# A change to a kernel

A Trainium2 kernel in raw Bass. Each change is traced through the code before it is run; then its result is given, and at the end why.

## The inputs

From the reference program:

~~~python
D_MODEL = 1024
BATCH = 1
SEQ = 256
DEPTH = 2
CHUNK = 64
N_A_LAYERS = DEPTH // 2
N_B_LAYERS = DEPTH - N_A_LAYERS
MIX_WIDTH = D_MODEL
MEM_TOKENS = 256
MEM_HEADS = 4
MEM_WIDTH = D_MODEL // 4
MEM_HEAD_DIM = MEM_WIDTH // MEM_HEADS
A_WIDTH = MIX_WIDTH - MEM_WIDTH
A_HEADS = 4
A_HEAD_DIM = A_WIDTH // A_HEADS
A_CONV = 4
B_HEAD_DIM = 64
B_HEADS = A_WIDTH // B_HEAD_DIM
B_WIDTH = B_HEADS * B_HEAD_DIM
BAND_CHUNKS = 9
BAND = BAND_CHUNKS * CHUNK
KV_PAD = BAND - CHUNK
MAX_REL = 128
REL_SIZE = MAX_REL + CHUNK
D_FF = ((8 * D_MODEL // 3 + 127) // 128) * 128
FFN_CONV = 3
A_IN = 4 * A_WIDTH + 2 * A_HEADS + MEM_WIDTH
B_IN = B_WIDTH + MEM_WIDTH
EPS = 1e-6
D_FF_2 = 2816
N_NORMS = 6
HEAD_DIM = 64
CONV_CH = 512
CONV_K = 31
SWA_HQ = 8
SWA_HKV = 2
SWA_G = SWA_HQ // SWA_HKV
WINDOW = 128
BLK = 128
FOX_H = 16
AB_IN = 2 * CONV_CH + SWA_HQ * HEAD_DIM + 2 * SWA_HKV * HEAD_DIM
AB_OUT = CONV_CH + SWA_HQ * HEAD_DIM
FOX_IN = 3 * FOX_H * HEAD_DIM + FOX_H
NEG = -1e30
def setup_inputs(seed=0):
    out = dict(first_inputs(seed))
    for name, value in second_inputs(seed + 1).items():
        if name != "x":
            out[name + "_2"] = value
    return out
def setup_inputs(seed=0):
    import zlib
    import numpy as np
    out = dict(_drawn_inputs(seed))
    spreads = {}
    factors = {'a_conv_b': 5.126, 'ffn_conv_b': 3.146, 'conv_ln_b_2': 3.628}
    for name, (base, spread) in spreads.items():
        noise = np.random.default_rng([zlib.crc32(name.encode()), seed]).standard_normal(out[name].shape)
        drawn = base * np.exp(spread * noise) if base else spread * noise
        out[name] = __import__('jax').numpy.asarray(drawn.astype(out[name].dtype))
    for name, factor in factors.items():
        out[name] = (out[name] * factor).astype(out[name].dtype)
    return out
~~~

## The kernel

This version passes the check below. Parts that the changes do not touch are left out, as marked.

~~~python
from contextlib import ExitStack
import concourse.bass as bass
from concourse import mybir
F32 = mybir.dt.float32
F32R = mybir.dt.float32r
BF16 = mybir.dt.bfloat16
ALU = mybir.AluOpType
ACT = mybir.ActivationFunctionType
AXX = mybir.AxisListType.X
P = 128
D = 1024
NCH = D // P
SEQ = 256
NTB = SEQ // P
HALF = 512
RING = 10
SLOTE = 1056
# ... lines 18 to 23 left out
A_WIDTH = 768
A_HEADS = 4
A_DH = A_WIDTH // A_HEADS
ACH = A_WIDTH // P
VA = A_DH + 1
DH = 64
B_HEADS = 12
REL = 192
CHUNK = 64
MEM_HEADS = 4
# ... lines 34 to 41 left out
CAUSAL = 3 * P
GATES = 2 * A_HEADS
# ... lines 44 to 53 stand in the diff
    GROUPS[("ffn", f)] = (FFN_AT[f], 4, 512)
def gate_slots(f, s):
    return FFN_AT[f] + 4 + 6 * (s - 1)
def down_slots(f, s):
# ... lines 58 to 74 stand in the diff
POST = 4
FINAL = EV[1]
FREED = {}
def count_releases():
    n = 0
    for name in ORDER:
# ... lines 81 to 85 left out
        if name[0] == "ffn":
            for s in range(1, STEPS):
                for part in range(2):
                    t = gate_slots(name[1], s) + 2 * part
# ... lines 90 to 100 stand in the diff
            [down_slots(name, s) + k for s in range(STEPS) for k in range(2)]
        for t in slots[:-1]:
# ... lines 103 to 112 left out
C_MIX, C_FFN, C_KV, C_FINAL, C_ACW, C_ACB, C_AHG = 0, 16, 32, 40, 48, 96, 108
C_NG2, C_LNG, C_LNB = 128, 224, 228
# ... lines 115 to 123 stand in the diff
    while left:
        n = min(left, P - at % P)
        out.append((at // P, at % P, n))
        at, left = at + n, left - n
    return out
# ... lines 129 to 139 stand in the diff
    return [(0, 256), (256, 512)] if kind.startswith("mem") else [(0, P), (P, CAUSAL)]
def build(nc, x, mem, norm_mix_g, norm_ffn_g, a_w_in, a_gate_b, a_conv_w, a_conv_b, a_head_g, a_w_out,
          kv_norm_g, w_kv, b_w_in, b_rel_bias, b_w_out, mem_w_kv, ffn_w_up, ffn_conv_w, ffn_conv_b,
# ... lines 143 to 146 left out
    with ctx:
# ... lines 148 to 152 left out
        with nc.sbuf_tensor("raw", [P, RING, SLOTE], F32) as raw:
# ... lines 154 to 156 left out
        act_parts = sb("act_parts", [P, 2, NCH, SEQ], F32R)
        with nc.sbuf_tensor("tk", [P, NTB, HALF], F32) as tk:
            pass
        hid_even = sb("hid_even", [P, 2, 2, SEQ], F32R)
        hid_odd = sb("hid_odd", [P, 2, 2, SEQ], F32R)
        rstd = sb("rstd", [P, SEQ])
        with nc.sbuf_tensor("post_g", [P, D], F32) as post_g:
            pass
        mem_out = sb("mem_out", [P, 2, MCH, SEQ], F32R)
        qk = sb("qk", [P, 16, SEQ])
# ... lines 167 to 173 left out
        ident = sb("ident", [P, P])
        mean_c = sb("mean_c", [P, P])
        turn8 = sb("turn8", [P, P])
# ... lines 177 to 196 left out
        rx = sb("rx", [P, NTB])
# ... lines 198 to 200 left out
        with nc.sbuf_tensor("rowf", [FOX_H, 2, CAUSAL], F32R) as rowf:
            pass
        misc = sb("misc", [P, 4 * CAUSAL])
        with nc.sbuf_tensor("aux", [P, B_HEADS * CAUSAL], F32) as aux:
# ... lines 205 to 214 left out
        relb = aux[:, :].rearrange("p (h k) -> p h k", h=B_HEADS)
# ... lines 216 to 226 left out
        qm = qk[:, 14:16, :]
        sqv = tk[:, :, :].rearrange("p b (c t) -> p (b c) t", c=2)
        rstd_c = qk[:, 5, :]
        def diag(j):
            if j < 16:
                return qk[:, 8 + j // 2, j % 2 * P:(j % 2 + 1) * P]
            if j < 30:
                at = (j - 16) // 7 * D + P + (j - 16) % 7 * P
# ... lines 235 to 245 left out
        def act_part(part, c, b):
            return act_parts[:, part, c, b * P:(b + 1) * P]
# ... lines 248 to 251 left out
        rstd2 = rstd[:, :].rearrange("p (a t) -> p a t", a=1).to_broadcast([P, 2, SEQ])
        def hid_whole(s, part):
            return (hid_odd if s % 2 else hid_even)[:, part, :, :]
        def hid_part(s, b, part):
            return hid_whole(s, part)[:, :, b * P:(b + 1) * P]
# ... lines 257 to 263 stand in the diff
            return 4 * NARROW if t in NARROW_SLOTS else 2 * HALF
        two = [ctx.enter_context(nc.psum_tensor(f"two{j}", [P, 1024], F32)) for j in range(4)]
        bank = [two[j // 2][:, j % 2 * 512:(j % 2 + 1) * 512] for j in range(8)]
        acc = [[bank[0], bank[1]], [bank[2], bank[3]]]
# ... lines 268 to 272 left out
        place, before = {}, {}
        for phase, ways in WAYS.items():
# ... lines 275 to 278 left out
        landed = [sem(f"landed{r}") for r in range(RING)]
        hi_done = sem("hi_done")
        lo_done = sem("lo_done")
        w_tm = sem("w_tm")
        w_dn = sem("w_dn")
        pj_full = [sem(f"pj_full{b}") for b in range(NTB)]
        pj_free = [sem(f"pj_free{b}") for b in range(NTB)]
        t_full = [sem(f"t_full{b}") for b in range(NTB)]
        t_free = [sem(f"t_free{b}") for b in range(NTB)]
        acc_full = sem("acc_full")
        xt_full = sem("xt_full")
        ah = sem("ah")
        al = sem("al")
# ... lines 292 to 302 left out
        fp_full = sem("fp_full")
        fp_taken = sem("fp_taken")
        rstd_ps = sem("rstd_ps")
# ... lines 306 to 338 left out
        h_olo = sem("h_olo")
# ... lines 340 to 386 left out
        def cols(c0, c=0, n=1):
            return par[:, c0 + c:c0 + c + n]
        @block.sync
        def _(sp):
            def slot_free(t):
                if t < RING:
                    return
                kind, n = FREED[t - RING]
                sp.wait_ge({"tm": w_tm, "pj": pj_full[1], "gu": gu_full, "fp": fp_full, "dn": w_dn, "acc": acc_full}[kind], n)
            def by_rows(w):
                return w.rearrange("(k p) n -> p k n", p=P)
            def group(name, w, n0):
                a, ns, n = GROUPS[name]
                k, v = NCH // ns, by_rows(w)
                for i in range(ns):
                    slot_free(a + i)
                    sp.dma_start(raw[:, (a + i) % RING, 0:k * n].rearrange("p (k n) -> p k n", k=k),
                                 v[:, i * k:(i + 1) * k, n0:n0 + n]).then_inc(landed[(a + i) % RING], 16)
# ... lines 405 to 448 left out
            def load_relb():
                sp.wait_ge(acc_full, 4 * EV["a"] + 4)
                sp.wait_ge(tab_out, 16)
                sp.dma_start(relb[:, :, 0:P],
                             bass.AP(tensor=tab_dram.tensor, offset=P, ap=[[1, P], [512, B_HEADS], [1, P]])).then_inc(relb_in, 16)
# ... lines 454 to 463 stand in the diff
            for name, n0 in (("ABG", 512), ("ABU", 0), ("ABQ", 1024), ("ABK", 1536)):
                group(name, ab_w_in_2[0], n0)
            out_rows("swa", ab_w_out_2[0])
            def swap_keys():
                for b in range(NTB):
                    sp.wait_ge(t_free[b], TI["ABK"] + 1)
                sp.dma_start(kswap[0:64, :], qk[64:128, 4, :]).then_inc(kswap_in, 16)
                sp.dma_start(kswap[64:128, :], qk[0:64, 4, :]).then_inc(kswap_in, 16)
            swap_keys()
            ffn(3, ffn_w_gate_2[0, 1], 0, ffn_w_up_2[0, 1], 0, ffn_w_down_2[0, 1])
# ... lines 474 to 488 stand in the diff
                for half in range(2):
                    sp.wait_ge(x_upd, 4 * EV[5] + 2 * b + half + 1)
                    sp.dma_start(out[0, b * P:(b + 1) * P, half * HALF:(half + 1) * HALF],
                                 x_tok[:, b, half * HALF:(half + 1) * HALF]).then_inc(stored, 16)
            sp.wait_ge(stored, 16 * 4)
        @block.gpsimd
        def _(pool):
# ... lines 496 to 545 left out
            for h in range(A_HEADS):
                pool.wait_ge(ml_e, h + 1)
                ev = e_sb[:, h % 2, :].rearrange("p (a k) -> p a k", a=3)[:, 0:3:2, :]
                nc.gpsimd.affine_select(out=ev, in_=ev, compare_op=ALU.is_ge, fill=0.0, base=0,
# ... lines 550 to 563 stand in the diff
                    pool.wait_ge(h_max, PAIR0["swa"] + n - 1)
                for half in range(2):
                    slope = 2.0 ** (-8.0 * (2 * n + half + 1) / SWA_HQ)
                    nc.gpsimd.tensor_scalar(swab[:, n % 2, half * CAUSAL:(half + 1) * CAUSAL], dist[:, :],
                                            -slope * DH ** 0.5, None, ALU.mult).then_inc(swab_ready, 1)
# ... lines 569 to 587 left out
        def _(act):
            split = [0]
            def splits(upto):
                while split[0] <= min(upto, SLOTS - 1):
                    t = split[0]
                    act.wait_ge(landed[t % RING], LANDED[t])
                    n = slot_size(t)
                    nc.scalar.copy(w_hi[:, t % RING, 0:n], raw[:, t % RING, 0:n]).then_inc(hi_done, 1)
                    split[0] += 1
# ... lines 597 to 621 left out
            def normed_hi(key, b):
                idx, inst, ni, col = NORMS[key]
                for half in range(2):
                    act.wait_ge(xt_full, 4 * idx + 2 * b + half + 1)
                    for c in range(4 * half, 4 * half + 4):
                        nc.scalar.activation(act_part(0, c, b), acc[b][half][:, c % 4 * P:(c % 4 + 1) * P], ACT.Copy,
                                             scale=cols(col, c)).then_inc(ah, 1)
# ... lines 629 to 646 left out
            def rx_ready(key, b):
                act.wait_ge(rx_done, 2 * NORMS[key][2] + b + 1)
            def whole(name, b):
                act.wait_ge(pj_full[b], GI[name] + 1)
# ... lines 651 to 701 left out
            def to_tk(name, key, b, n=HALF, at=0):
                whole(name, b)
                rx_ready(key, b)
                return nc.scalar.activation(tk[:, b, 0:n], pj[b][:, at:at + n], ACT.Copy, scale=rx[:, b:b + 1])
            def to_values(b, at, lo, n):
                return nc.scalar.activation(vtok[:, b, at:at + n], pj[b][:, lo:lo + n], ACT.Copy, scale=rx[:, b:b + 1])
            def turned(name, dst, b, n):
                act.wait_ge(t_full[b], TI[name] + 1)
                nc.scalar.copy(dst, tb[b][:, 0:n * P].rearrange("p (k t) -> p k t", k=n)).then_inc(t_free[b], 1)
# ... lines 711 to 726 left out
            def pt_copy(phase, n):
                kind, _, _ = PAIRS[phase][n]
                g, w = PAIR0[phase] + n, width(kind)
                act.wait_ge(h_pt, g + 1)
                if g >= 2:
                    act.wait_ge(h_o, g - 1)
                nc.scalar.copy(pt_sb[:, g % 2, :].rearrange("p (a n) -> p a n", a=2)[:, :, 0:w],
                               place[g][:, :].rearrange("p (a n) -> p a n", a=2)[:, :, 0:w]).then_inc(h_ptc, 1)
            def o_hi(phase, n):
                g, (kind, _, c) = PAIR0[phase] + n, PAIRS[phase][n]
                act.wait_ge(h_o, g + 1)
                nc.scalar.copy(out_whole(kind, c, 0), place[g][:, 0:SEQ]).then_inc(h_ohi, 1)
# ... lines 739 to 816 left out
            exps("a_mem", 0)
# ... lines 818 to 824 left out
            exps("a_mem", 1)
# ... lines 826 to 873 left out
            for b in range(NTB):
                for c in range(ACH):
                    if c % 4 == 0:
                        act.wait_ge(ml_t, 2 * b + c // 4 + 1)
                    nc.scalar.activation(act_part(0, c, b), hm_turned(b, c), ACT.Copy, scale=cols(C_AHG, c)).then_inc(ml_yhi, 1)
            splits(45)
# ... lines 880 to 907 stand in the diff
            arrive(EV[1], 2, ACT.Silu)
            ffn(2, False)
# ... lines 910 to 975 left out
                exps("fox", 2 * m)
# ... lines 977 to 979 left out
                exps("fox", 2 * m + 1)
# ... lines 981 to 993 left out
        def _(dve):
            chain = [0]
            split = [0]
            def step(ins):
                chain[0] += 1
                ins.then_inc(dve_step, 1)
                dve.wait_ge(dve_step, chain[0])
            def splits(upto):
                while split[0] <= min(upto, SLOTS - 1):
                    t = split[0]
                    dve.wait_ge(hi_done, t + 1)
                    r, n = t % RING, slot_size(t)
                    nc.vector.tensor_tensor(w_lo[:, r, 0:n], raw[:, r, 0:n], w_hi[:, r, 0:n], ALU.subtract).then_inc(lo_done, 1)
                    split[0] += 1
# ... lines 1008 to 1010 left out
            def rx_ready(key, b):
                dve.wait_ge(rx_done, 2 * NORMS[key][2] + b + 1)
            def normed_lo(key, b):
                idx, inst, ni, col = NORMS[key]
                for half in range(2):
                    dve.wait_ge(ah, 16 * inst + 8 * b + 4 * half + 4)
                    for c in range(4 * half, 4 * half + 4):
                        nc.vector.scalar_tensor_tensor(out=act_part(1, c, b), in0=acc[b][half][:, c % 4 * P:(c % 4 + 1) * P],
                                                       scalar=cols(col, c), in1=act_part(0, c, b), op0=ALU.mult,
                                                       op1=ALU.subtract).then_inc(al, 1)
# ... lines 1021 to 1130 left out
            def turned(name, dst, b, at, n):
                dve.wait_ge(t_full[b], TI[name] + 1)
                return nc.vector.tensor_copy(dst[:, :, b * P:(b + 1) * P],
                                             tb[b][:, at * P:(at + n) * P].rearrange("p (k t) -> p k t", k=n))
# ... lines 1135 to 1181 left out
            def o_lo(phase, n):
                g, (kind, _, c) = PAIR0[phase] + n, PAIRS[phase][n]
                dve.wait_ge(h_ohi, g + 1)
                nc.vector.tensor_tensor(out_whole(kind, c, 1), place[g][:, 0:SEQ], out_whole(kind, c, 0), ALU.subtract).then_inc(h_olo, 1)
# ... lines 1186 to 1348 left out
            for b in range(NTB):
                for c in range(ACH):
                    if c % 4 == 0:
                        dve.wait_ge(ml_yhi, ACH * b + min(c + 4, ACH))
                    nc.vector.scalar_tensor_tensor(out=act_part(1, c, b), in0=hm_turned(b, c), scalar=cols(C_AHG, c),
                                                   in1=act_part(0, c, b), op0=ALU.mult, op1=ALU.subtract).then_inc(ml_ylo, 1)
            splits(45)
# ... lines 1356 to 1378 stand in the diff
            arrive(EV[1], 2)
            ffn(2, False)
            arrive(EV[2], "swa")
            def take_u(b):
                dve.wait_ge(pj_full[b], GI["ABU"] + 1)
# ... lines 1384 to 1387 left out
            def tap(c, j):
                src = apad[:, c, j:j + SEQ]
# ... lines 1390 to 1446 left out
            def f_sums():
                dve.wait_ge(gates_c, 2)
                nc.vector.tensor_scalar(c_sb[:, :, :], st[:, 64:64 + NTB * FOX_H].rearrange("p (b h) -> p b h", b=2), DH ** 0.5,
                                        None, ALU.mult).then_inc(gates_a, 1)
            def f_rows():
                dve.wait_ge(gates_t, 2)
                nc.vector.tensor_copy(pick[:, :], ident[0:FOX_H, 0:FOX_H])
                step(nc.vector.tensor_scalar(rowc[:, :], st[0:FOX_H, SEQ:2 * SEQ], -1.0, None, ALU.mult))
                nc.vector.tensor_copy(rowf[:, 0, 0:P], rowc[:, 0:P])
# ... lines 1456 to 1465 stand in the diff
            take_fvb(0)
            splits(430)
# ... lines 1468 to 1470 left out
            sigmoid_end(2, FOX_H, 0)
            splits(432)
# ... lines 1473 to 1481 stand in the diff
                    o_lo("fox", 2 * m - 2)
                splits(t + 6)
                scores("fox", 2 * m)
                if m:
# ... lines 1486 to 1499 stand in the diff
            arrive(EV["fox"], 5)
            ffn(5, False)
# ... lines 1502 to 1504 left out
        def _(pe):
            def mm(dst, a, w, start, stop):
                return nc.tensor.matmul(dst, a, w, start=start, stop=stop, skip_group_check=True)
            def slot_ready(t):
                pe.wait_ge(lo_done, t + 1)
            def whole_slot(t, k):
                n = slot_size(t) // k
                return [w[:, t % RING, 0:k * n].rearrange("p (k n) -> p k n", k=k) for w in (w_hi, w_lo)]
            def project(name, b):
# ... lines 1514 to 1517 left out
                for k in range(NCH):
# ... lines 1519 to 1521 left out
                    hi, lo = whole_slot(t, per)
# ... lines 1523 to 1549 left out
            def turn(name, b, n, src=None):
                pe.wait_ge(pj_free[b], GI[name] + 1)
                if TI[name]:
                    pe.wait_ge(t_free[b], TI[name])
                src = tk[:, b, :] if src is None else src
                for c in range(n):
                    ins = nc.tensor.transpose(tb[b][:, c * P:(c + 1) * P], src[:, c * P:(c + 1) * P], ident[:, :])
                ins.then_inc(t_full[b], 1)
            def turn_x(key, b):
                idx = NORMS[key][0]
                for half in range(2):
# ... lines 1561 to 1565 left out
                        pe.wait_ge(x_upd, 4 * (idx - 2) + 2 * b + half + 1)
                    for c in range(4):
# ... lines 1568 to 1579 stand in the diff
                def gate_or_up(s, part):
                    n, dst = later(f, s), gate_up(s, part)
                    if s >= 3:
                        pe.wait_ge(ff_hid if part else ff_raw, n - 2)
                    elif s == 2:
                        pe.wait_ge(t_free[part], TI[("ffn", f)] + 1)
                    else:
                        pe.wait_ge(pj_free[part], GI[("ffn", f)] + 1)
                    for i in range(2):
                        t = gate_slots(f, s) + 2 * part + i
                        slot_ready(t)
                        hi, lo = whole_slot(t, 4)
# ... lines 1592 to 1599 left out
                def down(s, b):
# ... lines 1601 to 1606 left out
                    for half in range(2):
                        for k in range(2):
                            t = down_slots(f, s) + k
                            slot_ready(t)
                            hi, lo = whole_slot(t, 2)
# ... lines 1612 to 1616 left out
                            if end:
                                ins.then_inc(acc_full, 1)
                            elif b and half:
                                ins.then_inc(w_dn, 1)
# ... lines 1621 to 1627 stand in the diff
                gate_or_up(1, 1)
                for s in range(1, LAST):
# ... lines 1630 to 1637 left out
            def out_chunk(phase, ready, i, b):
                first, order, _ = OUT[phase]
                c, t = order[i], first + i
# ... lines 1641 to 1647 stand in the diff
                    mm(acc[b][half], a_hi, hi[:, half, :], i == 0, False)
                    mm(acc[b][half], a_hi, lo[:, half, :], False, False)
                    ins = mm(acc[b][half], a_lo, hi[:, half, :], False, end)
                    if end:
                        ins.then_inc(acc_full, 1)
                if b and not end:
                    ins.then_inc(w_dn, 1)
            def project_out(phase, ready, between=None):
# ... lines 1656 to 1682 left out
            def scores(phase, n):
                kind, h0, _ = PAIRS[phase][n]
                g = PAIR0[phase] + n
                if before[g]:
                    pe.wait_ge(h_olo, before[g])
                for half in range(2):
                    h = h0 + half
                    q, k = head_qk(kind, h)
                    dst = place[g][:, half * 512:(half + 1) * 512]
                    if kind == "fox":
# ... lines 1693 to 1704 stand in the diff
                g = PAIR0[phase] + n
                pe.wait_ge(h_p, g + 1)
# ... lines 1707 to 1713 left out
            def values(phase, n):
# ... lines 1715 to 1717 left out
                for half in range(2):
                    dst = place[g][DH * half:DH * (half + 1), :]
                    pt = pt_sb[:, g % 2, half * 512:(half + 1) * 512]
                    nc.tensor.matmul(dst[:, 0:SEQ], head_v(kind, h0 + half, 0), pt[:, 0:SEQ], start=True, stop=False,
                                     skip_group_check=True)
# ... lines 1723 to 1726 left out
            def attention(phase, between=None):
# ... lines 1728 to 1742 left out
            def all_taken(name, last_turn):
                for b in range(NTB):
                    pe.wait_ge(pj_free[b], GI[name] + 1)
                    pe.wait_ge(t_free[b], TI[last_turn] + 1)
# ... lines 1747 to 1860 left out
            def a_ready(c, b):
                if c < ACH:
# ... lines 1863 to 1906 stand in the diff
                    ins = nc.tensor.matmul(bank[i][:, 0:SEQ], diag(j), apad[:, PE_CHUNKS[i], j:j + SEQ], start=j == 0,
                                           stop=j == CONV_K - 1, skip_group_check=True)
# ... lines 1909 to 1951 left out
            def swa_ready(c, b):
                if c < CCH:
                    pe.wait_ge(cv_lo, c + 1)
                else:
                    pe.wait_ge(h_olo, PAIR0["swa"] + c - CCH + 1)
# ... lines 1957 to 1959 left out
            def f_turn():
                pe.wait_ge(gates_a, 2)
# ... lines 1962 to 1991 stand in the diff
            project("FVA", 1)
            fox_part(0, 0, 0)
# ... lines 1994 to 2055 left out
~~~

## The check

Each version is built for the chip and then run in the instruction-level simulator with its race detector on. The run must end, and the outputs must be finite and agree with the reference within bounds. A version can fail by a data race, a semaphore race, a deadlock, NaN or inf, wrong values, a read of memory that it has not written, or a refusal by the build. The simulator fills memory that was never written with NaN and refuses most reads of bytes that still belong to an earlier tile. The race detector takes semaphore waits and drains, with what follows from them, as order. Queue order serves between TensorE's matmuls and transposes, except in the row-tile case below; on another engine it does not order a compute instruction's write after an earlier compute instruction's read, whatever the distance. It also counts as data races, when nothing orders them, two engines on one PSUM bank and 32-partition quadrant, reads included; two matmuls from different row tiles of one tiling mode into one bank and quadrant; and two Pool instructions in which different Q7 cores both read or both write the same 16 partitions, the cores being counted from each operand's start partition. A wait on an engine's compute instruction covers its earlier compute instructions. Most reads of SBUF or PSUM bytes last written under another tensor's name are refused, padding included.

## Change 1, to the kernel above

~~~diff
--- before.py
+++ after.py
@@ -44,10 +44,11 @@
 NARROW = 264
 GROUPS = {"M0": (0, 4, 512), "M1": (4, 4, 512), "GQ": (8, 2, NARROW), "VO0": (10, 4, 512), "VO1": (14, 4, 512),
           "QK0": (18, 4, 512), "QK1": (22, 4, 512), "QK2": (26, 4, 512), "VO2": (30, 4, 512),
-          "KV0": (108, 4, 512), "KV1": (112, 4, 512), "KV2": (116, 4, 512), "BIN0": (120, 4, 512), "BIN1": (124, 4, 512),
+          "VA": (108, 4, 512), "VB": (126, 2, 256),
           "ABG": (268, 4, 512), "ABU": (272, 4, 512), "ABQ": (276, 4, 512), "ABK": (280, 2, 256),
           "FV0": (422, 4, 512), "FVB": (426, 2, NARROW), "FVA": (428, 2, NARROW)}
 FOX_PAIRS = 430
+BAND_PARTS = {"QM": 112, "Q0": 114, "Q1": 116, "Q2": 118, "K0": 120, "K1": 122, "K2": 124}
 FFN_AT = [42, 136, 202, 290, 356, 454]
 SLOTS = 520
 for f in range(6):
@@ -58,17 +59,21 @@
     return gate_slots(f, s + 1) + 4 if s < LAST else FFN_AT[f] + 64
 def fox_slots(m, part):
     return FOX_PAIRS + 4 * m + 2 * part
-SPREAD = [0, 1, 2, 3, 4, "fox", 5]
+PARTS = {"VA": list(BAND_PARTS.items()),
+         "FVA": [(("fox", m, part), fox_slots(m, part)) for m in range(4) for part in range(2)]}
+PART_AT = dict(PARTS["VA"] + PARTS["FVA"])
+PI = {name: n for n, name in enumerate(PART_AT)}
+SPREAD = [0, "kv", 1, 2, 3, 4, "fox", 5]
 def later(f, s):
     return LAST * f + s
 NARROW_SLOTS = {a + i for a, ns, n in GROUPS.values() if n == NARROW for i in range(ns)}
 ORDER = ["M0", "M1", "GQ", "VO0", "VO1", "QK0", "QK1", "QK2", "VO2"] + [("ffn", 0)] + \
-        ["KV0", "KV1", "KV2", "BIN0", "BIN1"] + [("ffn", 1)] + [("ffn", 2)] + ["ABG", "ABU", "ABQ", "ABK"] + [("ffn", 3)] + [("ffn", 4)] + \
+        ["VA", "VB"] + [("ffn", 1)] + [("ffn", 2)] + ["ABG", "ABU", "ABQ", "ABK"] + [("ffn", 3)] + [("ffn", 4)] + \
         ["FV0", "FVB", "FVA"] + [("ffn", 5)]
 GI = {name: n for n, name in enumerate(ORDER)}
 TI = {name: n for n, name in enumerate(g for g in ORDER if g not in
-                                       ("VO0", "VO1", "VO2", "KV2", "ABG", "FVB", "FVA", "FV0"))}
-OUT = {"a": (34, [6, 7, 0, 1, 2, 3, 4, 5], 2), "band": (128, [0, 1, 2, 3, 4, 5, 6, 7], 4),
+                                       ("VO0", "VO1", "VO2", "VA", "VB", "ABG", "FVB", "FVA", "FV0"))}
+OUT = {"a": (34, [6, 7, 0, 1, 2, 3, 4, 5], 2), "band": (128, [6, 7, 0, 1, 2, 3, 4, 5], 4),
        "swa": (282, [4, 5, 6, 7, 0, 1, 2, 3], 4), "fox": (446, [0, 1, 2, 3, 4, 5, 6, 7], 4)}
 EVENTS = ["a", 0, "band", 1, 2, "swa", 3, 4, "fox", 5]
 EV = {name: n for n, name in enumerate(EVENTS)}
@@ -90,11 +95,10 @@
                     n += 1
                     FREED[t] = ("tm", n)
                     FREED[t + 1] = ("gu", 2 * later(name[1], s) - 1 + part)
-        if name == "FVA":
-            for i in range(8):
-                n += 1
-                FREED[FOX_PAIRS + 2 * i] = ("tm", n)
-                FREED[FOX_PAIRS + 2 * i + 1] = ("fp", i + 1)
+        for part, t in PARTS.get(name, []):
+            n += 1
+            FREED[t] = ("tm", n)
+            FREED[t + 1] = ("fp", PI[part] + 1)
     n = 0
     for e, name in enumerate(EVENTS):
         slots = [OUT[name][0] + i for i in range(NCH)] if name in OUT else \
@@ -115,9 +119,9 @@
 C_FCW = [256, 384]
 C_FCB = [256 + 66, 384 + 66]
 C_CW, C_CB = 512, 636
-NORMS = {"a": (1, 1, 0, C_MIX), 0: (2, 2, 1, C_FFN), "kv": (3, 3, 2, C_KV), "band": (3, 4, 2, C_MIX + 8),
-         1: (4, 5, 3, C_FFN + 8), 2: (5, 6, 5, C_NG2), "swa": (6, 7, 6, C_NG2 + 16), 3: (7, 8, 7, C_NG2 + 32),
-         4: (8, 9, 8, C_NG2 + 48), "fox": (9, 10, 9, C_NG2 + 64), 5: (10, 11, 10, C_NG2 + 80)}
+NORMS = {"a": (1, 1, 0, C_MIX), 0: (2, 2, 1, C_FFN), "kv": (3, 3, 2, C_KV), "band": (3, 4, 2, C_MIX + 8), "kv2": (3, 5, 2, C_KV),
+         1: (4, 6, 3, C_FFN + 8), 2: (5, 7, 5, C_NG2), "swa": (6, 8, 6, C_NG2 + 16), 3: (7, 9, 7, C_NG2 + 32),
+         4: (8, 10, 8, C_NG2 + 48), "fox": (9, 11, 9, C_NG2 + 64), 5: (10, 12, 10, C_NG2 + 80)}
 N_FINAL = 4
 def a_head_rows(h):
     at, left, out = h * A_DH, A_DH, []
@@ -129,11 +133,11 @@
 def pairs(kind, heads, chunk):
     return [(kind, 2 * j, chunk + j) for j in range(heads // 2)]
 PAIRS = {"a_mem": pairs("mem0", MEM_HEADS, 6),
-         "band": pairs("band", B_HEADS, 0) + pairs("mem1", MEM_HEADS, 6),
+         "band": pairs("mem1", MEM_HEADS, 6) + pairs("band", B_HEADS, 0),
          "swa": pairs("swa", SWA_HQ, 4),
          "fox": pairs("fox", FOX_H, 0)}
 PAIR0 = {"a_mem": 0, "band": 2, "swa": 10, "fox": 14}
-WAYS = {"a_mem": (0, 0), "band": (0, 1, 2, 3) * 2, "swa": (1, 2, 3, 1), "fox": (0, 1, 3, 0, 1, 3, 2, 3)}
+WAYS = {"a_mem": (0, 0), "band": (3, 3, 0, 1, 3, 1, 2, 3), "swa": (1, 2, 3, 1), "fox": (0, 1, 3, 0, 1, 3, 2, 3)}
 def width(kind):
     return 512 if kind.startswith("mem") else CAUSAL
 def cuts(kind):
@@ -257,7 +261,9 @@
         def out_whole(kind, c, part):
             if kind == "fox" and c < 4:
                 return fox_parts[:, part, c, :]
-            if kind == "mem0":
+            if kind == "band" and c < 2:
+                return hid_odd[:, part, c, :]
+            if kind.startswith("mem"):
                 return mem_out[:, part, c - ACH, :]
             return act_parts[:, part, c, :]
         def slot_size(t):
@@ -454,10 +460,19 @@
                 sp.dma_start(relb[:, :, P:CAUSAL],
                              bass.AP(tensor=tab_dram.tensor, offset=0, ap=[[1, P], [512, B_HEADS], [1, 2 * P]])).then_inc(relb_in, 16)
             ffn(0, ffn_w_up[0], DFF, ffn_w_up[0], 0, ffn_w_down[0], {4: load_relb})
+            def part_rows(name, w, n0):
+                for i in range(2):
+                    t = PART_AT[name] + i
+                    slot_free(t)
+                    sp.dma_start(raw[:, t % RING, 0:2 * HALF].rearrange("p (k n) -> p k n", k=4),
+                                 by_rows(w)[:, 4 * i:4 * i + 4, n0:n0 + SEQ]).then_inc(landed[t % RING], 16)
+            group("VA", w_kv, A_WIDTH)
+            part_rows("QM", b_w_in[0], A_WIDTH)
             for j in range(3):
-                group(f"KV{j}", w_kv, j * HALF)
-            for j in range(2):
-                group(f"BIN{j}", b_w_in[0], j * HALF)
+                part_rows(f"Q{j}", b_w_in[0], j * SEQ)
+            for j in range(3):
+                part_rows(f"K{j}", w_kv, j * SEQ)
+            group("VB", w_kv, A_WIDTH + HALF)
             out_rows("band", b_w_out[0])
             ffn(1, ffn_w_up[1], DFF, ffn_w_up[1], 0, ffn_w_down[1])
             ffn(2, ffn_w_gate_2[0, 0], 0, ffn_w_up_2[0, 0], 0, ffn_w_down_2[0, 0])
@@ -474,15 +489,9 @@
             ffn(4, ffn_w_gate_2[1, 0], 0, ffn_w_up_2[1, 0], 0, ffn_w_down_2[1, 0])
             for name, n0 in (("FV0", 2048), ("FVB", 2824), ("FVA", 2560)):
                 group(name, fox_w_in_2[0], n0)
-            fv = by_rows(fox_w_in_2[0])
             for m in range(4):
                 for part in range(2):
-                    for i in range(2):
-                        t = fox_slots(m, part) + i
-                        n0 = part * D + m * SEQ
-                        slot_free(t)
-                        sp.dma_start(raw[:, t % RING, 0:2 * HALF].rearrange("p (k n) -> p k n", k=4),
-                                     fv[:, 4 * i:4 * i + 4, n0:n0 + SEQ]).then_inc(landed[t % RING], 16)
+                    part_rows(("fox", m, part), fox_w_in_2[0], part * D + m * SEQ)
             out_rows("fox", fox_w_out_2[0])
             ffn(5, ffn_w_gate_2[1, 1], 0, ffn_w_up_2[1, 1], 0, ffn_w_down_2[1, 1])
             for b in range(NTB):
@@ -550,14 +559,13 @@
                                         pattern=[[0, 2], [1, P]], channel_multiplier=-1).then_inc(ml_mask, 1)
             def gain_row(vec):
                 pool.dma_start(post_g[:, :], spread(vec, D)).then_inc(gain_in, 16)
-            pool.wait_ge(acc_full, 4 * EV["a"] + 4)
-            gain_row(final_g)
             pool.wait_ge(relb_in, 32)
             for half in (0, 2):
                 v = relb[CHUNK:P, :, half * P + CHUNK:(half + 1) * P]
                 ins = nc.gpsimd.memset(v, NEG)
             ins.then_inc(vec_const, 1)
             pool.wait_ge(acc_full, 4 * EV["band"] + 4)
+            gain_row(final_g)
             nc.gpsimd.memset(apad[:, :, 0:CONV_K - 1], 0.0).then_inc(vec_const, 1)
             def alibi(n):
                 if n >= 2:
@@ -880,28 +888,74 @@
             arrive(EV["a"], 0, ACT.Silu)
             ffn(0, True)
             arrive(EV[0], "kv", None)
-            def take_kv(j, b):
-                name = f"KV{j}"
-                if j == 0:
-                    ins = to_tk(name, "kv", b)
-                elif j == 1:
-                    to_tk(name, "kv", b, SEQ)
-                    ins = to_values(b, 0, SEQ, SEQ)
-                else:
-                    whole(name, b)
-                    ins = to_values(b, SEQ, 0, HALF)
-                ins.then_inc(pj_free[b], 1)
-            for j in range(3):
-                for b in range(NTB):
-                    take_kv(j, b)
-                    if j == 2:
-                        normed_hi("band", b)
-                    splits(GROUPS[f"KV{j}"][0] + 9 + 2 * b)
-            for j in range(2):
-                for b in range(NTB):
-                    to_tk(f"BIN{j}", "band", b).then_inc(pj_free[b], 1)
-                    splits(GROUPS[f"BIN{j}"][0] + 9 + 2 * b)
-            attention("band", lambda n: splits(137) if n == 1 else None)
+            def take_v(name, b, at, n):
+                whole(name, b)
+                rx_ready("kv", b)
+                to_values(b, at, 0, n).then_inc(pj_free[b], 1)
+            def hi_chunk(key, c, b):
+                nc.scalar.activation(act_part(0, c, b), acc[b][c // 4][:, c % 4 * P:(c % 4 + 1) * P], ACT.Copy,
+                                     scale=cols(NORMS[key][3], c)).then_inc(ah, 1)
+            def band_hi(b):
+                if b == 0:
+                    whole("VA", 0)
+                for c in range(NCH):
+                    if b and c % 2 == 0:
+                        act.wait_ge(w_tm, FREED[108 + c // 2][1]) if c < 6 else whole("VA", 1)
+                    hi_chunk("band", c, b)
+            def keys_hi(half):
+                act.wait_ge(fp_full, PI["Q2"] + 1) if half else act.wait_ge(w_tm, FREED[PART_AT["Q2"]][1])
+                for c in range(4 * half, 4 * half + 4):
+                    for b in range(NTB):
+                        hi_chunk("kv2", c, b)
+            take_v("VA", 0, 0, HALF)
+            band_hi(0)
+            splits(115)
+            band_hi(1)
+            take_v("VA", 1, 0, HALF)
+            splits(117)
+            exps("band", 0)
+            splits(119)
+            pt_copy("band", 0)
+            o_hi("band", 0)
+            splits(120)
+            keys_hi(0)
+            splits(121)
+            keys_hi(1)
+            splits(122)
+            exps("band", 1)
+            splits(123)
+            pt_copy("band", 1)
+            splits(124)
+            exps("band", 2)
+            o_hi("band", 1)
+            splits(125)
+            exps("band", 3)
+            splits(126)
+            pt_copy("band", 2)
+            exps("band", 4)
+            splits(127)
+            pt_copy("band", 3)
+            o_hi("band", 2)
+            splits(128)
+            take_v("VB", 0, HALF, SEQ)
+            pt_copy("band", 4)
+            o_hi("band", 3)
+            splits(129)
+            take_v("VB", 1, HALF, SEQ)
+            exps("band", 5)
+            o_hi("band", 4)
+            splits(130)
+            exps("band", 6)
+            pt_copy("band", 5)
+            splits(131)
+            o_hi("band", 5)
+            pt_copy("band", 6)
+            exps("band", 7)
+            splits(133)
+            o_hi("band", 6)
+            pt_copy("band", 7)
+            splits(135)
+            o_hi("band", 7)
             splits(141)
             arrive(EV["band"], 1, ACT.Silu)
             ffn(1, True)
@@ -1356,23 +1410,78 @@
             arrive(EV["a"], 0)
             ffn(0, True)
             arrive(EV[0], "kv")
-            for j in range(2):
-                splits(115 + 4 * j)
-                for b in range(NTB):
-                    splits(GROUPS[f"KV{j}"][0] + 9 + 2 * b)
-                    turned(f"KV{j}", qk[:, 6:10, :] if j == 0 else qk[:, 10:12, :], b, 0, 4 - 2 * j).then_inc(t_free[b], 1)
-            normed_lo("band", 0)
+            def lo_chunk(key, c, b):
+                nc.vector.scalar_tensor_tensor(out=act_part(1, c, b), in0=acc[b][c // 4][:, c % 4 * P:(c % 4 + 1) * P],
+                                               scalar=cols(NORMS[key][3], c), in1=act_part(0, c, b), op0=ALU.mult,
+                                               op1=ALU.subtract).then_inc(al, 1)
+            def band_lo(b):
+                for c in range(NCH):
+                    dve.wait_ge(ah, 16 * NORMS["band"][1] + 8 * b + c + 1)
+                    lo_chunk("band", c, b)
+            def keys_lo(half):
+                for c in range(4 * half, 4 * half + 4):
+                    for b in range(NTB):
+                        dve.wait_ge(ah, 16 * NORMS["kv2"][1] + 2 * c + b + 1)
+                        lo_chunk("kv2", c, b)
+            def take_part(name, src, dst):
+                dve.wait_ge(fp_full, PI[name] + 1)
+                nc.vector.tensor_tensor(dst, src.rearrange("p (k t) -> p k t", k=2), rstd2, ALU.mult).then_inc(fp_taken, 1)
+            band_lo(0)
+            splits(115)
+            band_lo(1)
+            dve.wait_ge(rstd_ps, SPREAD.index("kv") + 1)
+            step(nc.vector.tensor_copy(rstd[:, :], bank[6][:, 0:SEQ]))
+            splits(116)
+            take_part("QM", bank[7], qm)
+            splits(117)
+            scores("band", 0)
+            splits(118)
+            take_part("Q0", bank[4], qk[:, 0:2, :])
+            probs("band", 0)
+            splits(119)
+            take_part("Q1", bank[5], qk[:, 2:4, :])
+            o_lo("band", 0)
+            splits(120)
+            keys_lo(0)
+            scores("band", 1)
+            splits(121)
+            keys_lo(1)
+            take_part("Q2", bank[4], qk[:, 4:6, :])
+            splits(122)
+            probs("band", 1)
+            splits(123)
+            take_part("K0", bank[5], qk[:, 6:8, :])
+            splits(124)
+            scores("band", 2)
+            o_lo("band", 1)
             splits(125)
-            normed_lo("band", 1)
+            take_part("K1", bank[4], qk[:, 8:10, :])
+            scores("band", 3)
+            probs("band", 2)
+            splits(126)
+            scores("band", 4)
+            probs("band", 3)
+            splits(127)
+            take_part("K2", bank[5], qk[:, 10:12, :])
+            o_lo("band", 2)
+            probs("band", 4)
+            splits(128)
+            o_lo("band", 3)
             splits(129)
-            for b in range(NTB):
-                turned("BIN0", qk[:, 0:4, :], b, 0, 4).then_inc(t_free[b], 1)
-                splits(131 + 2 * b)
-            for b in range(NTB):
-                turned("BIN1", qk[:, 4:6, :], b, 0, 2)
-                turned("BIN1", qm, b, 2, 2).then_inc(t_free[b], 1)
+            scores("band", 5)
+            o_lo("band", 4)
+            splits(130)
+            scores("band", 6)
+            probs("band", 5)
+            splits(131)
+            probs("band", 6)
+            o_lo("band", 5)
+            scores("band", 7)
+            splits(133)
+            probs("band", 7)
+            o_lo("band", 6)
             splits(135)
-            attention("band", lambda n: splits(137) if n == 1 else None)
+            o_lo("band", 7)
             splits(141)
             arrive(EV["band"], 1)
             ffn(1, True)
@@ -1456,10 +1565,8 @@
                 step(nc.vector.tensor_copy(rowf[:, 0, P:CAUSAL], rowc[:, :]))
                 nc.vector.tensor_tensor(rowf[:, 1, 0:P], rowc[:, 0:P], rowf[:, 0, 0:P], ALU.subtract)
                 nc.vector.tensor_tensor(rowf[:, 1, P:CAUSAL], rowc[:, :], rowf[:, 0, P:CAUSAL], ALU.subtract).then_inc(gates_m, 1)
-            def take_part(m, part):
-                dve.wait_ge(fp_full, 2 * m + part + 1)
-                nc.vector.tensor_tensor(qk[:, 8 * part + 2 * m:8 * part + 2 * m + 2, :],
-                                        bank[4 + part].rearrange("p (k t) -> p k t", k=2), rstd2, ALU.mult).then_inc(fp_taken, 1)
+            def take_pair(m, part):
+                take_part(("fox", m, part), bank[4 + part], qk[:, 8 * part + 2 * m:8 * part + 2 * m + 2, :])
             dve.wait_ge(rstd_ps, SPREAD.index("fox") + 1)
             step(nc.vector.tensor_copy(rstd[:, :], acc[0][0][:, 0:SEQ]))
             splits(429)
@@ -1473,9 +1580,9 @@
             f_sums()
             splits(433)
             f_rows()
-            take_part(0, 0)
+            take_pair(0, 0)
             splits(435)
-            take_part(0, 1)
+            take_pair(0, 1)
             for m in range(4):
                 t = fox_slots(m, 0)
                 if m:
@@ -1486,14 +1593,14 @@
                     o_lo("fox", 2 * m - 1)
                 splits(t + 7)
                 if m < 3:
-                    take_part(m + 1, 0)
+                    take_pair(m + 1, 0)
                 scores("fox", 2 * m + 1)
                 splits(t + 8)
                 probs("fox", 2 * m)
                 probs("fox", 2 * m + 1)
                 splits(t + 9)
                 if m < 3:
-                    take_part(m + 1, 1)
+                    take_pair(m + 1, 1)
             o_lo("fox", 6)
             o_lo("fox", 7)
             splits(459)
@@ -1568,12 +1675,27 @@
                         ins = nc.tensor.transpose(acc[b][half][:, c * P:(c + 1) * P],
                                                   x_tok[:, b, (4 * half + c) * P:(4 * half + c + 1) * P], ident[:, :])
                     ins.then_inc(xt_full, 1)
-            def spread_rstd(key):
+            def spread_rstd(key, dst):
                 for b in range(NTB):
                     pe.wait_ge(rx_done, 2 * NORMS[key][2] + b + 1)
-                    ins = nc.tensor.matmul(acc[0][0][:, b * P:(b + 1) * P], rx[:, b:b + 1].to_broadcast([P, P]), ident[:, :],
+                    ins = nc.tensor.matmul(dst[:, b * P:(b + 1) * P], rx[:, b:b + 1].to_broadcast([P, P]), ident[:, :],
                                            start=True, stop=True, skip_group_check=True)
                 ins.then_inc(rstd_ps, 1)
+            def part(name, dst, i, normed=None):
+                t = PART_AT[name] + i
+                slot_ready(t)
+                hi, lo = whole_slot(t, 4)
+                for k in range(4):
+                    c = 4 * i + k
+                    if normed:
+                        pe.wait_ge(ah, normed(c))
+                        pe.wait_ge(al, normed(c))
+                    for j in range(2):
+                        d, w = dst[:, j * SEQ:(j + 1) * SEQ], slice(j * P, (j + 1) * P)
+                        mm(d, hi[:, k, w], act_parts[:, 0, c, :], c == 0 and j == 0, False)
+                        mm(d, hi[:, k, w], act_parts[:, 1, c, :], False, False)
+                        ins = mm(d, lo[:, k, w], act_parts[:, 0, c, :], False, c == NCH - 1)
+                ins.then_inc(fp_full if i else w_tm, 1)
             def ffn(f, conv):
                 def turn_hid(b):
                     turn(("ffn", f), b, 4 if conv else 2, gu_t[b] if conv else hid_t[b])
@@ -1621,7 +1743,7 @@
                 turn_x(f, 0)
                 first_project(("ffn", f), 0, f, lambda: turn_x(f, 1))
                 first_project(("ffn", f), 1, f)
-                spread_rstd(f)
+                spread_rstd(f, acc[0][0])
                 turn_hid(0)
                 gate_or_up(1, 0)
                 turn_hid(1)
@@ -1641,7 +1763,7 @@
                 slot_ready(t)
                 ready(c, b)
                 hi, lo = whole_slot(t, 2)
-                kind = "mem0" if phase == "a" and c >= ACH else phase
+                kind = "mem" if phase in ("a", "band") and c >= ACH else phase
                 a_hi, a_lo = (out_whole(kind, c, part)[:, b * P:(b + 1) * P] for part in range(2))
                 end = i == NCH - 1
                 for half in range(2):
@@ -1693,12 +1815,11 @@
                         for part in range(2):
                             nc.tensor.matmul(dst[:, 0:CAUSAL], pick[:, h:h + 1].to_broadcast([FOX_H, P]), rowf[:, part, :],
                                              start=part == 0, stop=False, skip_group_check=True)
+                    if kind == "band":
+                        nc.tensor.matmul(dst[:, 0:CAUSAL], turn8[:, :], relb[:, h, :], start=True, stop=False, skip_group_check=True)
                     for b, (lo, hi) in enumerate(cuts(kind)):
-                        ins = nc.tensor.matmul(dst[:, lo:hi], q[:, b * P:(b + 1) * P], k[:, 0:hi - lo], start=kind != "fox",
-                                               stop=kind != "band", skip_group_check=True)
-                        if kind == "band":
-                            ins = nc.tensor.matmul(dst[:, lo:hi], turn8[:, :], relb[:, h, lo:hi], start=False, stop=True,
-                                                   skip_group_check=True)
+                        ins = nc.tensor.matmul(dst[:, lo:hi], q[:, b * P:(b + 1) * P], k[:, 0:hi - lo],
+                                               start=kind not in ("fox", "band"), stop=True, skip_group_check=True)
                 ins.then_inc(h_s, 1)
             def turns(phase, n):
                 kind, _, _ = PAIRS[phase][n]
@@ -1863,44 +1984,89 @@
                     pe.wait_ge(ml_ylo, ACH * b + c + 1)
             project_out("a", a_ready, {2: turn_heads})
             ffn(0, True)
+            def band_normed(c):
+                return 16 * NORMS["band"][1] + NCH + c + 1
+            def keys_normed(c):
+                return 16 * NORMS["kv2"][1] + 2 * c + 2
+            def band_part(name, dst, i):
+                if i == 0 and name in ("Q2", "K0", "K1", "K2"):
+                    pe.wait_ge(fp_taken, PI[name] - 1)
+                part(name, dst, i, {"QM": band_normed, "K0": keys_normed}.get(name))
+            def band_out(i, b):
+                if i == 0:
+                    pe.wait_ge(h_olo, PAIR0["band"] + (6 if b else 3))
+                out_chunk("band", lambda c, b: pe.wait_ge(h_olo, PAIR0["band"] + (c - 6 if c >= 6 else c + 2) + 1), i, b)
             turn_x("kv", 0)
-            first_project("KV0", 0, "kv", lambda: turn_x("kv", 1))
-            first_project("KV0", 1, "kv")
-            turn("KV0", 0, 4)
-            project("KV1", 0)
-            turn("KV0", 1, 4)
-            project("KV1", 1)
-            turn("KV1", 0, 2)
-            project("KV2", 0)
-            turn("KV1", 1, 2)
-            project("KV2", 1)
-            first_project("BIN0", 0, "band")
-            first_project("BIN0", 1, "band")
-            turn("BIN0", 0, 4)
-            project("BIN1", 0)
-            turn("BIN0", 1, 4)
-            project("BIN1", 1)
-            turn("BIN1", 0, 4)
-            turn("BIN1", 1, 4)
-            all_taken("BIN1", "BIN1")
+            first_project("VA", 0, "kv", lambda: turn_x("kv", 1))
+            first_project("VA", 1, "kv")
+            spread_rstd("kv", bank[6])
+            band_part("QM", bank[7], 0)
+            band_part("QM", bank[7], 1)
+            pe.wait_ge(pj_free[0], GI["VA"] + 1)
+            band_part("Q0", bank[4], 0)
+            pe.wait_ge(fp_taken, PI["QM"] + 1)
+            scores("band", 0)
+            band_part("Q0", bank[4], 1)
+            pe.wait_ge(pj_free[1], GI["VA"] + 1)
+            band_part("Q1", bank[5], 0)
+            turns("band", 0)
+            band_part("Q1", bank[5], 1)
+            values("band", 0)
+            band_part("Q2", bank[4], 0)
+            scores("band", 1)
+            band_part("Q2", bank[4], 1)
+            band_part("K0", bank[5], 0)
+            band_part("K0", bank[5], 1)
+            turns("band", 1)
+            band_part("K1", bank[4], 0)
+            values("band", 1)
             pe.wait_ge(vec_const, 1)
-            def last_of_pairs(phase, n):
-                return lambda: [stage(phase, n + k) for k, stage in ((1, turns), (0, values)) if n + k < len(PAIRS[phase])]
-            def attention_start(phase):
-                last = len(PAIRS[phase])
-                for n in range(last):
-                    scores(phase, n)
-                    if n >= 1:
-                        turns(phase, n - 1)
-                    if n >= 2:
-                        values(phase, n - 2)
+            pe.wait_ge(fp_taken, PI["K0"] + 1)
+            scores("band", 2)
+            band_part("K1", bank[4], 1)
+            scores("band", 3)
+            band_part("K2", bank[5], 0)
+            turns("band", 2)
+            pe.wait_ge(fp_taken, PI["K1"] + 1)
+            scores("band", 4)
+            band_part("K2", bank[5], 1)
+            turns("band", 3)
+            values("band", 2)
+            project("VB", 0)
+            turns("band", 4)
+            values("band", 3)
+            pe.wait_ge(fp_taken, PI["K2"] + 1)
+            project("VB", 1)
+            scores("band", 5)
+            values("band", 4)
+            band_out(0, 0)
+            band_out(1, 0)
+            for b in range(NTB):
+                pe.wait_ge(pj_free[b], GI["VB"] + 1)
+            scores("band", 6)
+            band_out(2, 0)
+            band_out(3, 0)
+            turns("band", 5)
+            band_out(4, 0)
+            values("band", 5)
+            scores("band", 7)
+            turns("band", 6)
+            band_out(0, 1)
+            band_out(1, 1)
+            band_out(2, 1)
+            values("band", 6)
+            turns("band", 7)
+            band_out(3, 1)
+            band_out(5, 0)
+            values("band", 7)
+            band_out(6, 0)
+            band_out(7, 0)
+            for i in range(4, NCH):
+                band_out(i, 1)
+            ffn(1, True)
+            ffn(2, False)
             def pair_ready(phase, first):
                 return lambda c, b: pe.wait_ge(h_olo, PAIR0[phase] + c - first + 1)
-            attention_start("band")
-            pe.wait_ge(h_olo, PAIR0["band"] + 6)
-            project_out("band", pair_ready("band", 0), {1: last_of_pairs("band", 6), 3: last_of_pairs("band", 7)})
-            ffn(1, True)
-            ffn(2, False)
             def conv_taps(i, lo, hi):
                 for j in range(lo, hi):
                     pe.wait_ge(diags, CONV_K * i + j + 1)
@@ -1962,30 +2128,22 @@
                 for b in range(NTB):
                     ins = nc.tensor.transpose(st[0:FOX_H, SEQ + b * P:SEQ + (b + 1) * P], c_sb[:, b, :], ident[:, :])
                 ins.then_inc(gates_t, 1)
-            def fox_part(m, part, i):
-                dst, t = bank[4 + part], fox_slots(m, part) + i
+            def fox_part(m, which, i):
+                name = ("fox", m, which)
                 if i == 0 and m:
-                    pe.wait_ge(fp_taken, 2 * m + part - 1)
+                    pe.wait_ge(fp_taken, PI[name] - 1)
                 if i == 0 and m == 0:
-                    pe.wait_ge(pj_free[part], GI["FVA"] + 1)
-                slot_ready(t)
-                hi, lo = whole_slot(t, 4)
-                for k in range(4):
-                    for j in range(2):
-                        c, d, w = 4 * i + k, dst[:, j * SEQ:(j + 1) * SEQ], slice(j * P, (j + 1) * P)
-                        mm(d, hi[:, k, w], act_parts[:, 0, c, :], c == 0 and j == 0, False)
-                        mm(d, hi[:, k, w], act_parts[:, 1, c, :], False, False)
-                        ins = mm(d, lo[:, k, w], act_parts[:, 0, c, :], False, c == NCH - 1)
-                ins.then_inc(fp_full if i else w_tm, 1)
+                    pe.wait_ge(pj_free[which], GI["FVA"] + 1)
+                part(name, bank[4 + which], i)
             def fox_scores(n):
-                pe.wait_ge(fp_taken, 2 * (n // 2) + 2)
+                pe.wait_ge(fp_taken, PI[("fox", n // 2, 1)] + 1)
                 scores("fox", n)
             def fox_out(i, b):
                 out_chunk("fox", pair_ready("fox", 0), i, b)
             turn_x("fox", 0)
             first_project("FV0", 0, "fox", lambda: turn_x("fox", 1))
             first_project("FV0", 1, "fox")
-            spread_rstd("fox")
+            spread_rstd("fox", acc[0][0])
             project("FVB", 0)
             project("FVB", 1)
             project("FVA", 0)
~~~

### Trace

1. The diff, hunk by hunk.
- Tables: KV0-2/BIN0-1 become VA (slots 108-111), seven two-slot parts QM, Q0-Q2, K0-K2 (112-125) and VB (126-127).
- `PARTS`/`PI`/`SPREAD`/`ORDER`/`TI`/`OUT`: part numbering 0-6, then fox from 7; a rstd spread for "kv"; band output order 6,7,0..5.
- `FREED`: parts release by `w_tm`, then `fp_full`.
- `NORMS`: "kv2" as instance 5, later instances up by one.
- `PAIRS`/`WAYS`: mem pairs first, new PSUM places.
- `out_whole`: band chunks 0,1 go to `hid_odd`, mem1 to `mem_out`.
- sync: `part_rows`, new load order.
- Pool: `gain_row` moved after the band output.
- ACT: `band_hi`, `keys_hi`, `take_v`, hand-laid attention. `band_hi` and `keys_hi` read `acc` banks 0-3, write `act_parts`, raise `ah`.
- DVE: `band_lo`, `keys_lo`, `take_part`. `band_lo` and `keys_lo` read `acc` banks 0-3 and raise `al`; `take_part` raises `fp_taken`.
- fox: `take_pair` wrapper.
- PE: `spread_rstd(key, dst)`, `part`, bias matmul first in band scores, interleaved band schedule.

2. Slots and counts. Does the release order match issue order? PE issues VA, QM, Q0, Q1, Q2, K0, K1, K2, VB; the tables list them in that order. `PI` gives QM 0 ... K2 6, and `part` raises `fp_full` once for each at `i == 1`, so slot 113 is released at `fp_full` 1 and slot 125 at 7. Fox starts at 8, and `take_part` waits `PI[name] + 1`, the same numbering.

3. Bank reuse by parts. Q2 on bank 4 waits `fp_taken` `PI["Q2"] - 1` = 2, which is QM and Q0 taken; bank 4's previous tenant is Q0. K0 waits 3, covering Q1 on bank 5; K1 waits 4, covering Q2; K2 waits 5, covering K0. All four close.

4. `act_parts` overwrites. `band_hi(0)` begins with `whole("VA", 0)`, so PE has finished reading token block 0. `band_hi(1)` waits `FREED[108 + c // 2][1]` on `w_tm` for c = 0,2,4, and `whole("VA", 1)` for c = 6; a VA slot holds two k chunks, so this tracks PE's reads chunk by chunk. The inside of `project` is left out. `keys_hi(0)` waits the `w_tm` release of slot 118, the half of Q2 reading chunks 0-3; `keys_hi(1)` waits `fp_full` 4. The SBUF writes are ordered after the reads.

5. Readers of the new chunks. QM waits `ah` and `al` at 64 + 8 + c + 1 = 73 for c = 0: that covers all of block 0 and chunk 0 of block 1. K0 waits 80 + 2c + 2, which covers both blocks of chunk c in the order `keys_hi` issues them. PE therefore reads finished data.

6. The PSUM side of the same chunks. `hi_chunk` on ACT reads `acc[b][c // 4][:, c % 4 * P:...]`, so chunks 0-3 of block 0 are all in `bank[0]` and 4-7 in `bank[1]`, over all 128 partitions. `lo_chunk` on DVE reads exactly the same slice as `in0`. Can ACT and DVE be in one bank together? The removed `normed_lo("band", b)` waited `16 * inst + 8 * b + 4 * half + 4`, so DVE entered a bank only after ACT had made all four of its reads there. The new `band_lo` waits `16 * NORMS["band"][1] + 8 * b + c + 1`.

7. First trips by hand. ACT, b = 0: chunk 0 reads bank 0 columns 0-127 and raises `ah` to 65; chunk 1 follows at once with no wait (the inner `act.wait_ge` is guarded by `if b`), reading bank 0 columns 128-255. DVE waits `ah` 65 and reads bank 0 columns 0-127. The `ah` count of 65 orders DVE's chunk 0 after ACT's chunk 0 only. ACT's chunk 1, 2 and 3 reads are unordered with it: ACT waits for nothing DVE raises inside `band_hi(0)`. The Trainium skill, on the PSUM page, states that a ScalarE read with a VectorE read on one bank and 32-partition quadrant raises `PSUM_COLLISION`, disjoint columns included, and that such reads mostly return wrong data.

8. Could another wait supply the order? On DVE, before `band_lo(0)` there is `arrive(EV[0], "kv")`, older work. Inside the loop only `ah` values 65, 66, ... 72 are waited for. At c = 3 the wait of 68 clears bank 0, but DVE's chunk 0-2 reads were already issued. For b = 1, ACT's waits on `w_tm` order PE against ACT, not DVE's `band_lo` reads against ACT; chunk 1 of block 1 has no wait at all, so bank 2 is shared with DVE's chunk 0 as well. No printed line closes it.

9. `keys_hi`/`keys_lo` repeat it. ACT issues (c0,b0), (c0,b1), (c1,b0); DVE waits 81 for (c0,b0), while ACT's (c1,b0) reads the same bank 0. Waits at 16·5 + 2c + b + 1 likewise order only the chunks up to the one being read, not the later ones in the same bank.

10. Remaining places. Place 3 is banks 6 and 7: the rstd copy and QM's take both precede `fp_taken` 1, which PE awaits before `scores("band", 0)`. Slots 126-127 are taken by `project("VB", b)`, and `o_hi("band", 4)`, the first write to `act_parts` chunk 2 for outputs, follows `take_v("VB", 1, ...)`, hence PE's last VB read. Pairs 2 and 3 write `hid_odd` instead, so they do not touch the chunks VB still reads. The bias matmul writes 0:384 with start, and the two q·k cuts then add without it. These hold.

11. Progress. PE's Q0-Q1 parts need slots up to 117; ACT splits to 117 before `exps("band", 0)`, and to 119 before it waits on `values`. `keys_hi(0)` comes after `splits(120)`, past Q2's first slot 118. No cycle appears at this stage, so the run reaches the unordered reads.

12. Weighing. The ACT and DVE reads of banks 0-3 are unordered on every schedule, starting with `band_lo(0)` chunk 0 against `band_hi(0)` chunk 1, and the check counts two engines reading one bank and quadrant as a data race. The forecast is a data race reported there, ahead of any value comparison.

Verdict before the run: it fails with a data race (chance of passing: 4 in 100).

### Result

The version failed with a data race.

~~~text
PsumBankConflict: PSUM bank conflict (core 0): DVE READ(two0) and the earlier Activation READ(two0) both use PSUM bank 0, partitions 0-31, and nothing orders them: the earlier instruction is Activation instruction #324 and engine DVE is only synchronized with Activation instructions through #321.
Prior Instruction I-1917 : ACT Activation out=[dt.float32r@act_parts_set+768:[[4096, 128], [1, 128]]] in=[dt.float32@two0_set+384:[[1024, 128], [1, 128]], 0, dt.float32@par_set+11:[[640, 128], [1, 1]], 0] func=ActivationFunctionType.Copy  update:S[ah]++1
Current Instruction I-4470 : DVE TensorScalarPtr wait:S[ah]>=65 out=[dt.float32r@act_parts_set+2048:[[4096, 128], [1, 128]]] in=[dt.float32@two0_set:[[1024, 128], [1, 128]], dt.float32@par_set+8:[[640, 128], [1, 1]], dt.float32r@act_parts_set:[[4096, 128], [1, 128]]] op0=AluOpType.mult reverse0=False op1=AluOpType.subtract reverse1=False apply_transpose=False is_tensor_scalar_addr=False is_scalar_tensor_tensor=True is_tensor_tensor_scan=False negate_second_output=False  update:S[al]++1
~~~

## Trying a fix

Steps 7 and 9 found this: `ah` 65 covers Activation #321, chunk 0, while #324 reads chunk 3 (`two0` offset 384). The mirrored slip is in `band_hi(1)`: its `w_tm` wait likely does not cover DVE's remaining "kv" reads of bank 2; an `al` wait does.

~~~diff
--- before.py
+++ after.py
@@ -900,4 +900,6 @@
                     whole("VA", 0)
                 for c in range(NCH):
+                    if c % 4 == 0:
+                        act.wait_ge(al, 16 * NORMS["kv"][1] + 8 * b + c + 4)
                     if b and c % 2 == 0:
                         act.wait_ge(w_tm, FREED[108 + c // 2][1]) if c < 6 else whole("VA", 1)
@@ -1417,10 +1419,11 @@
             def band_lo(b):
                 for c in range(NCH):
-                    dve.wait_ge(ah, 16 * NORMS["band"][1] + 8 * b + c + 1)
+                    if c % 4 == 0:
+                        dve.wait_ge(ah, 16 * NORMS["band"][1] + 8 * b + c + 4)
                     lo_chunk("band", c, b)
             def keys_lo(half):
+                dve.wait_ge(ah, 16 * NORMS["kv2"][1] + 8 * half + 8)
                 for c in range(4 * half, 4 * half + 4):
                     for b in range(NTB):
-                        dve.wait_ge(ah, 16 * NORMS["kv2"][1] + 2 * c + b + 1)
                         lo_chunk("kv2", c, b)
             def take_part(name, src, dst):
~~~

DVE now enters a bank only after Activation's last read there: `ah` 68, 72, 76 and 80 for "band", 88 and 96 for "kv2". Activation waits for `al` 52, 56, 60 and 64, all older "kv" work, so no cycle forms. The `keys_hi(1)` reads use banks 1 and 3, apart from `keys_lo(0)` on 0 and 2. The remaining risk is a second fault in the hand-laid schedule or in left-out lines. Chance of passing: 77 in 100.

The patched version deadlocked.

~~~text
DeadlockException: Deadlock detected!
simulate(): machine quiescent with 12 timeline(s) still parked — deadlock:
  Core 0: PE waits for DVE, DVE waits for ACT, ACT waits for PE.
  Core 0: PE is stuck at I-9911 (EventSemaphore, just before kernel.py:1617): lo_done (Sem111) is 131 and must be >= 132. DVE I-4655 (TensorTensor, kernel.py:1062) would add 1, but DVE is stuck at it; 388 more instructions would add to it.
  Core 0: DVE is stuck at I-4655 (TensorTensor, kernel.py:1062): hi_done (Sem110) is 131 and must be >= 132. ACT I-2070 (TensorCopy, kernel.py:603) would add 1, but comes 2 instructions after I-2067, where ACT is stuck; 388 more instructions would add to it.
  Core 0: ACT is stuck at I-2067 (EventSemaphore, just before kernel.py:741): h_pt (Sem176) is 7 and must be >= 8. PE I-9924 (Matmult, kernel.py:1835) would add 1, but comes 12 instructions after I-9911, where PE is stuck; 14 mo
~~~

### A second try, on top of the first

The first fault is gone: no bank conflict is reported, and a deadlock which that fault had hidden now shows. PE stands before slot 131, `lo_done` 132, in `band_out(3, 0)`. DVE stands in `splits(131)`, needing `hi_done` 132. ACT waits for `h_pt` 8, which is 2 + 5 + 1, in `pt_copy("band", 5)`, one line ahead of its own `splits(131)`. PE raises that count in `turns("band", 5)`, behind `band_out(3, 0)`. The change's hand-laid order set this off. A second cycle lies behind it: `values("band", 5)` follows `band_out(4, 0)`, hence slot 132, yet both engines split 132 only in `splits(133)`, after `o_hi("band", 5)` or `o_lo("band", 5)`, which need those values. The repair must split through 132 before `pt_copy("band", 5)` on ACT and before `o_lo("band", 5)` on DVE.

~~~diff
--- before.py
+++ after.py
@@ -949,6 +949,6 @@
             splits(130)
             exps("band", 6)
+            splits(132)
             pt_copy("band", 5)
-            splits(131)
             o_hi("band", 5)
             pt_copy("band", 6)
@@ -1477,5 +1477,5 @@
             scores("band", 6)
             probs("band", 5)
-            splits(131)
+            splits(132)
             probs("band", 6)
             o_lo("band", 5)
~~~

Slots 131 and 132 reuse 121 and 122, which K0 and K1 released before `scores("band", 6)`, so both splits can run when reached. PE then passes `turns("band", 5)` and `values("band", 5)`. Slot 133 is split before `probs("band", 7)` and `pt_copy("band", 7)` are needed, and slots 134 and 135 are first read after `values("band", 7)`. No further cycle shows in the printed order. A race or wrong count later in the run, unseen until now, is the risk. Chance of passing: 77 in 100.

The patched version passed the check.

The run confirms that both patches together clear the bank conflict and the deadlock in the check; the patched version was not run on a chip. Together the patches cure both faults. They give up the per-chunk overlap of the two engines inside a bank, and `keys_lo` now waits for Activation's reads of two banks at once. The second try's "must" was too strict for Activation: slot 131 has to be split before `pt_copy("band", 5)`, but slot 132 only before `o_hi("band", 5)`. The second cycle, on slot 132, was read from the code and did not show in a run. The `al` wait, which rests on a guess at left-out lines and was not tested alone, is likely redundant at 52 and 56. Moving `band_out(3, 0)` behind `turns("band", 5)` and `band_out(4, 0)` behind `turns("band", 6)` on PE is another place to mend, by the printed order; it was not run.

## Why change 1 failed

The rule that decides the race is on the Trainium skill's PSUM page and in the check: two engines on one bank and quadrant collide, reads included. The page reports error 1004 and mostly wrong data for colliding reads, so the fault is real on the chip wherever the two reads overlap in time. Before the change, `normed_lo` waited `+ 4 * half + 4`, so DVE entered a bank after all four ACT reads there.

The second fault follows another rule. An engine that feeds a queue through in-order work must not place a wait ahead of the split that the awaited work needs. PE reads a weight slot only after ACT and then DVE have split it. ACT cannot reach a split placed behind a wait on later PE work. Before the change both engines had split up to slot 135 ahead of `attention("band", ...)`, likely long before PE's output projection needed those slots.

The trace in hindsight. The forecast of a data race was right. Steps 6 to 8 decided it and hold. The message names chunk 3 where step 12 forecast chunk 1; step 7 had already listed both as unordered. Step 9's `keys_hi` conflict is real by the code; the patched version removes it, but no run tested it alone. Steps 4 and 10 rest on left-out lines for `project` and the places.

Two things were missed. Block 1's ACT reads could also meet DVE's "kv" reads, which likely turns on `first_project` and was not run alone. Step 11 stopped where the run would reach the race and did not follow the split order to the output chunks; the second run showed the deadlock there.

To carry over. When a per-bank handoff between ScalarE and VectorE reads of PSUM is refined to per-chunk counts, check that every access the first engine makes to that bank and quadrant is still ordered with the second engine's, by the count or by a wait the other way, since different columns of one bank and quadrant still collide. When a schedule is laid by hand, trace it to its end: each slot must be split before the first wait on work that PE issues behind that slot.
